# Transformer trunk with modulated feed-forwards, windowed attention, pooling and gated recurrence

A Trainium2 kernel in raw Bass, and a series of changes to it. Each change is traced through the code, then its result is given.

The sync engine loads weight panels into `raw`; the scalar engine copies each to a high part `wh`, Pool subtracts to make the low part `wl`, and the tensor engine runs three matmul passes for each tile. Panels are numbered through the whole trunk, and `hi_done`, `split_ready` and `panel_used` count them from one engine to the next. Activations are split in the same way into `hh`/`hl`, and for the recurrent block into `ch`/`cl` and `yh`/`yl`. The vector and scalar engines evacuate PSUM; in the attention block, on the vector engine, `project` writes `pT`, `vtok`, `kT` and `qT` and counts its work in `proj_done`. Many SBUF regions are reused under several names, so semaphore counts order each reuse between engines.

## The inputs

The reference program's inputs, by name, type and shape:

~~~text
x: float32 [1, 512, 1024]
c: float32 [1, 1024]
ctx: float32 [1, 256, 1024]
c_ctx: float32 [1024]
ada_w: float32 [2, 1024, 9216]
ada_b: float32 [2, 9216]
norm_g: float32 [2, 3, 1024]
ffn_w_gu: float32 [2, 2, 1024, 5632]
ffn_w_down: float32 [2, 2, 2816, 1024]
ab_w_in: float32 [1, 1024, 2048]
ab_w_out: float32 [1, 1024, 1024]
pool_w: float32 [1, 4, 128, 128]
pool_scale: float32 [1, 512]
na_rpb: float32 [1, 8, 15, 31]
rg_w_in: float32 [1, 1024, 2560]
rg_conv_w: float32 [1, 4, 1280]
rg_conv_b: float32 [1, 1280]
rg_gate_w: float32 [1, 2, 2, 10, 128, 128]
rg_gate_b: float32 [1, 2, 2, 1280]
rg_lambda: float32 [1, 2, 1280]
rg_w_out: float32 [1, 1280, 1024]
final_g: float32 [1024]
~~~

## The kernel

This version passes the check below. Parts that the changes do not touch are left out, as marked.

~~~python
from contextlib import ExitStack
import concourse.bass as bass
from concourse import mybir
ALU = mybir.AluOpType
ACT = mybir.ActivationFunctionType
F32 = mybir.dt.float32
F32R = mybir.dt.float32r
AX_X = mybir.AxisListType.X
ds = bass.ds
P = 128
D = 1024
KD = D // P
SEQ = 512
CTX = 256
T = SEQ + CTX
GRID_W = 64
GRID_R = SEQ // GRID_W
DFF = 2816
KF = DFF // P
KC = KF // 2
MODS = 9 * KD
EPS = 1e-6
WINDOWS = (2, 4, 8, 16)
KP = 4
HEADS = 8
DH = 64
NB = 16
SLAB = 32
BLOCKS = GRID_W // NB
RPB_R = 2 * GRID_R - 1
RPB_C = 2 * NB - 1
KR = 10
CONV = 4
RG_C = 8.0
R_ADAB = 0
R_NORM = R_ADAB + 2 * MODS
R_FINAL = R_NORM + 6 * KD
R_PSCALE = R_FINAL + KD
R_CONVW = R_PSCALE + KP
R_CONVB = R_CONVW + CONV * KR
R_GATEB = R_CONVB + KR
R_LAM = R_GATEB + 4 * KR
R_C = R_LAM + 2 * KR
R_CC = R_C + KD
ROWS = R_CC + KD
GROUPS = [(R_C, KD), (R_CC, KD), (R_ADAB, 2 * MODS), (R_NORM, 6 * KD), (R_FINAL, KD), (R_PSCALE, KP),
          (R_CONVW, CONV * KR), (R_CONVB, KR), (R_GATEB, 4 * KR), (R_LAM, 2 * KR)]
ROW_DMAS = sum((r + n - 1) // P - r // P + 1 for r, n in GROUPS)
PAD_X = 8
PAD_C = PAD_X + SEQ + 16
PADW = PAD_C + CTX + 8
TG = PAD_C + CTX - PAD_X
GAP_C = PAD_C - PAD_X
NK = SLAB * GRID_R
SLABS = 2 * BLOCKS
SLAB_AT = [min(max(NB * j - NB // 2, 0), GRID_W - SLAB) for j in range(BLOCKS)]
VARIANT = [0, 1, 1, 2]
SHIFT = [16, 8, 0]
TABLE = 7 * RPB_C + SLAB + 16
SBUF_END = 229344
def trunk(nc, x, c, ctx_in, c_ctx, ada_w, ada_b, norm_g, w_gu, w_down, ab_in, ab_out, pool_w,
# ... lines 62 to 64 left out
    def stage(name, panels, kt):
        first[name] = len(ktiles)
        stages.append(name)
        ktiles.extend([kt] * panels)
    def ffn_stages(f):
        for h in range(2):
            stage(f"gu{f}{h}", 2 * KC, KD)
            stage(f"dn{f}{h}", KD, KC)
# ... lines 73 to 81 left out
    NPANELS = len(ktiles)
# ... lines 83 to 94 left out
    UPD = {}
# ... lines 96 to 99 left out
    NORMS = ["in", "dn01", "about", "dn11", "dn21", "rgout", "dn31"]
    with ExitStack() as stack:
        top = [16512]
        def at(name, shape, dt, where):
            return nc.alloc_sbuf_tensor_at(name, shape, dt, offset=where)
        def size(shape):
            n = 4
            for s in shape[1:]:
                n *= s
            return (n + 31) // 32 * 32
        def sb(name, shape, dt=F32):
            where = top[0]
            top[0] += size(shape)
            return at(name, shape, dt, where)
        def psum(name, shape):
            return stack.enter_context(nc.psum_tensor(name, shape, F32))
        def sem(name):
            return stack.enter_context(nc.semaphore(name))
# ... lines 118 to 145 left out
        sbuf = sb("work_s", [P, 2, T])
        gbuf = sb("work_g", [P, 2, T])
        normed = [sbuf[:, 0, :], sbuf[:, 1, :], gbuf[:, 0, :], gbuf[:, 1, :]]
        acc = sb("sum_sq", [P, T])
        ada_sum = sb("ada_sums", [P, 2, 2 * P])
        def alias(start, end):
            where = [start]
            def take(name, shape, dt=F32):
                a = where[0]
                where[0] += size(shape)
                assert where[0] <= end, (name, where[0], end)
                return at(name, shape, dt, a)
            return take
        pro = alias(h_at, g_at)
        xin = pro("x_rows", [P, T // P, D])
        rowbuf = pro("vector_rows", [P, 3, P])
        ada0_sum = pro("ada_first_sums", [P, 2, 2, ADA0_W])
        ada0 = alias(g_at, g_end)("ada_first", [P, KD, 2 * ADA0 * P])
        att = alias(g_at, g_end)
        vtok = att("v_tokens", [P, T // P, KP * P])
        vslab = att("v_slabs", [P, SLABS, KP * P])
        qT = att("q_t", [P, KP, T])
        kT = att("k_t", [P, KP, T])
        pT = att("p_t", [P, KP, PADW])
        att_f = at("mixed", [P, 2, T], F32, g_at)
        window = at("window", [P, 2, PADW], F32, scr_at)
        prob = at("prob", [P, 2, 512], F32, scr_at)
        prob_t = at("prob_t", [P, 2, 512], F32, scr_at + size([P, 2, 512]))
        att2 = alias(scr_at + size([P, 4, T]), SBUF_END)
        bias = att2("bias", [P, 2, 3, NK])
        table = att2("rpb_table", [P, 2, TABLE])
        mask = att2("mask", [P, 3, NK])
        rowmax = att2("neg_max", [P, 2])
        rowsum = att2("row_sum", [P, 2])
        rowinv = att2("row_inv", [P, 2])
        inv_n = att2("inv_n", [P, NB])
        first_key = att2("first_key", [P, 4])
        poolw = at("pool_weights", [P, KP, P], F32, ada_at)
        key_col = at("key_col", [P, NK], F32, scr_at)
        key_ge = at("key_ge", [P, NK], F32, scr_at + 4 * NK)
        int_n = at("int_n", [P, NK], mybir.dt.int32, scr_at + 8 * NK)
        int_p = at("int_p", [P, 4], mybir.dt.int32, scr_at + 12 * NK)
        rg = alias(g_at, g_end)
        yh = rg("y_hi", [P, KR, SEQ], F32R)
        yl = rg("y_lo", [P, KR, SEQ], F32R)
# ... lines 191 to 231 left out
        ada_landed = sem("ada_landed")
        ada_summed = sem("ada_summed")
        ada0_summed = sem("ada0_summed")
        ada_used = sem("ada_used")
        mods_done = sem("mods_done")
        coef_done = sem("coef_done")
        rows_landed = sem("rows_landed")
        x_landed = sem("x_landed")
        ada0_landed = [sem(f"ada0_landed{i}") for i in range(4)]
        const_done = sem("const_done")
        cols_t = sem("cols_t")
        cols_done = sem("cols_done")
        cvec_done = sem("cvec_done")
        xt_done = sem("xt_done")
        out_t = sem("out_t")
        out_copied = sem("out_copied")
        out_stored = sem("out_stored")
        proj_done = sem("proj_done")
        v_stored = sem("v_stored")
        v_loaded = sem("v_loaded")
        rpb_padded = sem("rpb_padded")
        rpb_opened = sem("rpb_opened")
        table_landed = [sem("table_landed0"), sem("table_landed1")]
        iota_done = sem("iota_done")
        mask_done = sem("mask_done")
        bias_done = sem("bias_done")
        poolw_landed = sem("poolw_landed")
        pooled_done = sem("pooled_done")
        poolmm_done = sem("poolmm_done")
        mixed_done = sem("mixed_done")
        mixed_hi = sem("mixed_hi")
        mixed_split = sem("mixed_split")
        scores_done = sem("scores_done")
        max_done = sem("max_done")
        prob_done = sem("prob_done")
        prob_scaled = sem("prob_scaled")
        turned_done = sem("turned_done")
# ... lines 269 to 291 left out
        def chained(engine, done):
            count = [0]
            def link(instruction):
                instruction.then_inc(done, 1)
                count[0] += 1
                engine.wait_ge(done, count[0])
            return link
        def sums_before(q):
            return (q - ADA0) * (2 * KD)
        def ada_seen(q):
            return q - (ADA0 - 2)
        SPANS = [(0, 0, SEQ), (1, SEQ, T)]
        def norm_tiles(name):
            return (SEQ if name in X_ONLY else T) // P
        def norm_tiles_before(i):
            return sum(norm_tiles(name) for name in NORMS[:i])
        NORM_AT = {name: i for i, name in enumerate(NORMS)}
        SITE = {"dn00": 0, "dn01": 0, "about": 1, "dn10": 2, "dn11": 2, "dn20": 3, "dn21": 3,
                "rgout": 4, "dn30": 5, "dn31": 5}
        X_ONLY = ("rgout", "dn30", "dn31")
        GU_BEFORE = {(f, h): (2 * f + h) * KC for f in range(4) for h in range(2)}
        def shift_tile(site):
            return 3 * KD * site
        def u_panel(n):
            return P_RG if n == 0 else P_RG + 3 * n - 1
        def g_panel(n):
            return P_RG + 1 if n == 0 else P_RG + 3 * n + 1
        def gate_panel(n):
            return min(P_RG + 3 * (n + 1), P_RG + 3 * KR - 1)
        P_AB, P_ABOUT, P_RG, P_RGOUT = first["abin"], first["about"], first["rg"], first["rgout"]
        STEPS = [(h, j) for h in range(HEADS) for j in range(BLOCKS + 2)]
        @block.sync
        def _(sp):
            landed = [0]
            def span(start, n):
                return ds(start if isinstance(start, int) else sp.snap(start), n)
# ... lines 328 to 350 left out
            for i in range(4):
                chunk = slice(i * ADA0_W, (i + 1) * ADA0_W)
                sp.dma_start(ada0[:, :, chunk], w0[:, :, chunk]).then_inc(ada0_landed[i], 16)
            def load(p, par, kt, src):
                if not isinstance(p, int) or p >= 2:
                    sp.wait_ge(split_ready, p - 1)
                sp.dma_start(raw[:, par, 0:kt * P].rearrange("p (k n) -> p k n", n=P), src).then_inc(raw_landed[par], 16)
            def load_ada(q, col, layer):
                w = ada_w[layer].rearrange("(k p) n -> p k n", p=P)[:, :, span(col * (2 * P), 2 * P)]
                if not isinstance(q, int) or q > ADA0:
                    sp.wait_ge(ada_summed, sums_before(q))
                sp.dma_start(ada_raw[:, :, :], w).then_inc(ada_landed, 16)
# ... lines 363 to 370 left out
            def ffn(f):
                layer, which = divmod(f, 2)
                gu = w_gu[layer, which].rearrange("(k p) n -> p k n", p=P)
                dn = w_down[layer, which].rearrange("(k p) n -> p k n", p=P)
                for h in range(2):
                    p0 = first[f"gu{f}{h}"]
                    def gate_up(i, between):
                        load(i * 2 + p0, 0, KD, gu[:, :, span(i * P + h * KC * P, P)])
                        between()
                        load(i * 2 + (p0 + 1), 1, KD, gu[:, :, span(i * P + (DFF + h * KC * P), P)])
                    if p0 == 0:
                        load(0, 0, KD, gu[:, :, 0:P])
                        load(1, 1, KD, gu[:, :, DFF:DFF + P])
                        load_ada(ADA0, ADA0, 0)
                        pad_rpb()
                    with_ada(ada_first.get(f"gu{f}{h}"), int(p0 == 0), KC, gate_up)
                    p0 = first[f"dn{f}{h}"]
                    def down(i, between):
                        for r in range(2):
                            load(i * 2 + (p0 + r), r, KC, dn[:, h * KC:(h + 1) * KC, span(i * (2 * P) + r * P, P)])
                            if r == 0:
                                between()
                    with_ada(ada_first.get(f"dn{f}{h}"), 0, KD // 2, down)
            def pad_rpb():
                flat = rpb.rearrange("o h r c -> o (h r c)")
                n = HEADS * RPB_R * RPB_C
                sp.dma_start(rpb_pad[:, 16:16 + n], flat).then_inc(rpb_padded, 16)
                sp.dma_start(rpb_pad[:, 0:16], flat[:, 0:16]).then_inc(rpb_padded, 16)
                sp.dma_start(rpb_pad[:, 16 + n:32 + n], flat[:, 0:16]).then_inc(rpb_padded, 16)
            def open_rpb():
                sp.wait_ge(rpb_padded, 48)
                for h in range(HEADS):
                    src = bass.AP(tensor=rpb_pad.tensor, offset=h * RPB_R * RPB_C, ap=[[1, NB], [RPB_C, GRID_R], [1, TABLE]])
                    sp.dma_start(rpb_open[h].rearrange("(c r) n -> c r n", r=GRID_R), src).then_inc(rpb_opened, 16)
# ... lines 405 to 407 left out
            for n in range(4):
# ... lines 409 to 412 left out
                with sp.Fori(0, 2) as i:
                    for r in range(2):
                        load(i * 2 + (P_AB + 4 * n + r), r, KD, win[:, :, span(i * (2 * P) + (order[n] * KP + r) * P, P)])
            sp.wait_ge(proj_done, 2 + 8)
            vc = v_cols.rearrange("(c r) n -> r c n", r=GRID_R)
            for r in range(GRID_R):
                sp.dma_start(vc[r], vtok[GRID_W * (r % 2):GRID_W * (r % 2 + 1), r // 2, :]).then_inc(v_stored, 16)
            sp.wait_ge(v_stored, 16 * GRID_R)
            for j in range(BLOCKS):
# ... lines 422 to 439 left out
            DR = KR * P
            def load_u(p, par, n):
                load(p, par, KD, rin[:, :, span(n * P + DR, P)])
            def load_g(p, par, n):
                src = rin[:, :, 0:P] if isinstance(n, int) and n == 0 else rin[:, :, P:DR][:, :, ds((n - 1) * P, P)]
                load(p, par, KD, src)
            def load_gates(p, par, n):
                src = gw[ds(n, 1)].rearrange("o k b j -> (o k) b j")
                load(p, par, 4, src)
# ... lines 449 to 473 left out
        def _(pool):
            nc.gpsimd.memset(ident[:, :], 0.0).then_inc(const_done, 1)
            nc.gpsimd.memset(ones[:, :], 1.0).then_inc(const_done, 1)
            pool.wait_ge(const_done, 1)
            nc.gpsimd.affine_select(out=ident[:, :], in_=ident[:, :], compare_op=ALU.not_equal, fill=1.0, base=0,
                                    pattern=[[-1, P]], channel_multiplier=1).then_inc(const_done, 1)
            def low(p, par, kt):
                pool.wait_ge(hi_done, p + 1)
                nc.gpsimd.tensor_tensor(wl[:, par, 0:kt * P], raw[:, par, 0:kt * P],
                                        wh[:, par, 0:kt * P].bitcast(F32), ALU.subtract).then_inc(split_ready, 1)
            def pairs(p0, start, count, kt):
                with pool.Fori(start, count) as i:
                    for r in range(2):
                        low(i * 2 + (p0 + r), r, kt)
            def norm(name):
                i = NORM_AT[name]
                for k in range(KD):
                    pool.wait_ge(h_hi_done, i * KD + k + 1)
                    nc.gpsimd.tensor_tensor(hl[:, k, 0:SEQ], normed[k % 4][:, 0:SEQ], hh[:, k, 0:SEQ].bitcast(F32),
                                            ALU.subtract).then_inc(h_ready, 1)
            def ffn(f, after):
                low(first[f"gu{f}0"], 0, KD)
                low(first[f"gu{f}0"] + 1, 1, KD)
                norm(after)
                pairs(first[f"gu{f}0"], 1, KC, KD)
                pairs(first[f"dn{f}0"], 0, KD // 2, KC)
                pairs(first[f"gu{f}1"], 0, KC, KD)
                pairs(first[f"dn{f}1"], 0, KD // 2, KC)
# ... lines 502 to 504 left out
            norm("dn01")
            pool.wait_ge(h_ready, (NORM_AT["dn01"] + 1) * KD)
            nc.gpsimd.iota(int_n[:, :], [[1, SLAB], [0, GRID_R]], base=0, channel_multiplier=0).then_inc(iota_done, 1)
            nc.gpsimd.iota(int_p[:, 0:1], [[0, 1]], base=0, channel_multiplier=1).then_inc(iota_done, 1)
            pairs(P_AB, 1, 8, KD)
            for h in range(HEADS):
# ... lines 511 to 517 left out
                for v in range(3):
                    t = bass.AP(tensor=table[:, :, :].tensor, offset=table[:, h % 2, SHIFT[v]:SHIFT[v] + 1].offset,
                                ap=[list(table[:, 0, 0:1].ap[0]), [1, SLAB], [RPB_C, GRID_R]])
                    last = nc.gpsimd.tensor_tensor(bias[:, h % 2, v, :].rearrange("p (c r) -> p c r", r=GRID_R), t,
                                                   mask[:, v, :].rearrange("p (c r) -> p c r", r=GRID_R), ALU.add)
                last.then_inc(bias_done, 1)
            pairs(P_ABOUT, 1, KD // 2, KD)
            ffn(1, "about")
            ffn(2, "dn11")
            low(P_RG, 0, KD)
            low(P_RG + 1, 1, KD)
            norm("dn21")
            def conv_low(n):
                pool.wait_ge(conv_hi, n + 1)
                nc.gpsimd.tensor_tensor(cl[n % 2][:, :], conv[n % 2][:, :], ch[n % 2][:, :].bitcast(F32),
                                        ALU.subtract).then_inc(conv_split, 1)
            def y_low(n):
                pool.wait_ge(y_hi_done, n + 1)
                nc.gpsimd.tensor_tensor(yl[:, n, :], yf[:, :], yh[:, n, :].bitcast(F32),
                                        ALU.subtract).then_inc(y_split, 1)
            conv_low(0)
            for n in range(1, KR):
                p = P_RG + 3 * n - 1
                low(p, (n + 1) % 2, KD)
                low(p + 1, n % 2, 4)
                low(p + 2, (n + 1) % 2, KD)
                if n >= 2:
                    y_low(n - 2)
                conv_low(n)
            low(P_RG + 3 * KR - 1, 1, 4)
            y_low(KR - 2)
            low(P_RGOUT, 0, KR)
            low(P_RGOUT + 1, 1, KR)
            y_low(KR - 1)
            pairs(P_RGOUT, 1, KD // 2, KR)
            ffn(3, "rgout")
        @block.scalar
        def _(act):
            chain = chained(act, act_step)
            def high(p, par=None):
                kt = KD
                if isinstance(p, int):
                    if p >= NPANELS:
                        return
                    par, kt = p % 2, ktiles[p]
                    land = 16 * (p // 2 + 1)
                    if p >= 2:
                        act.wait_ge(panel_used, p - 1)
                    act.wait_ge(raw_landed[par], land)
                nc.scalar.activation(wh[:, par, 0:kt * P], raw[:, par, 0:kt * P], ACT.Copy).then_inc(hi_done, 1)
            def silu(F, p):
                act.wait_ge(panel_used, p + 1)
                act.wait_ge(gate_up_done, F + 1)
                if f_width[0] == T:
                    nc.scalar.activation(sbuf[:, 0, :], pA[:, 0:T], ACT.Silu).then_inc(silu_done, 1)
                else:
                    nc.scalar.activation(sbuf[:, 0, 0:SEQ], pA[:, 0:SEQ], ACT.Silu).then_inc(silu_done, 1)
            f_width = [T]
            def gate_up(f, h):
                f_width[0] = SEQ if f == 3 else T
                p0, F0 = first[f"gu{f}{h}"], GU_BEFORE[f, h]
                with act.Fori(0, KC - 1) as i:
                    silu(i + F0, i * 2 + p0)
                    for r in range(2):
                        act.wait_ge(panel_used, i * 2 + (p0 + r + 1))
                        act.wait_ge(raw_landed[r], i * 16 + 16 * ((p0 + r) // 2 + 2))
                        high(None, r)
# ... lines 585 to 587 left out
            def square(name, k):
                i = NORM_AT[name]
                W = SEQ if name in X_ONLY else T
                act.wait_ge(resid_done, UPD[name] + k + 1)
                if k >= 3:
                    act.wait_ge(sum_done, i * (KD - 1) + k - 2)
                dst = acc if k == 0 else sbuf[:, k % 2, :]
                nc.scalar.activation(dst[:, 0:W], resid[:, k, 0:W], ACT.Square).then_inc(square_done, 1)
            def norm(name):
                i = NORM_AT[name]
                W = SEQ if name in X_ONLY else T
# ... lines 599 to 614 left out
                for k in range(KD):
# ... lines 616 to 622 left out
                    act.wait_ge(mod_done, i * KD + k + 1)
                    nc.scalar.activation(hh[:, k, 0:SEQ], rows[:, 0:SEQ], ACT.Copy).then_inc(h_hi_done, 1)
            def copy_turned(s):
                j, b = STEPS[s][1], s % 2
                W = NK + CTX if j < BLOCKS else CTX
                act.wait_ge(turned_done, s + 1)
                if s >= 2:
                    act.wait_ge(pv_done, s - 1)
                nc.scalar.activation(prob_t[:, b, 0:W], pB[:, b * 512:b * 512 + W], ACT.Copy).then_inc(prob_t_done, 1)
# ... lines 632 to 638 left out
            def ffn(f):
                for h in range(2):
                    gate_up(f, h)
                    outputs(f"dn{f}{h}", first[f"dn{f}{h}"])
                norm(f"dn{f}1")
# ... lines 644 to 657 left out
            for g in range(KP):
# ... lines 659 to 665 left out
                act.wait_ge(mixed_done, g + 1)
                nc.scalar.activation(hh[:, g, :], att_f[:, g % 2, :], ACT.Copy).then_inc(mixed_hi, 1)
            for s, (h, j) in enumerate(STEPS):
                W = NK + CTX if j < BLOCKS else CTX
# ... lines 670 to 682 left out
            def u_rows(n):
                act.wait_ge(panel_used, u_panel(n) + 1)
                if n == 0:
                    act.wait_ge(rg_ready, 1)
# ... lines 687 to 690 left out
            def gelu_rows(n):
                act.wait_ge(panel_used, g_panel(n) + 1)
                if n >= 1:
                    act.wait_ge(gelu_done, n)
                nc.scalar.activation(gel_q[:, :], pB[:, 0:SEQ], ACT.Square, scale=0.044715 ** 0.5).then_inc(gelu_q, 1)
            def gelu_tanh(n):
                act.wait_ge(gelu_z, n + 1)
                nc.scalar.activation(gel_q[:, :], gel_z[:, :], ACT.Tanh, scale=(2 / 3.141592653589793) ** 0.5)\
                    .then_inc(gelu_t, 1)
            def gates(n):
                act.wait_ge(panel_used, gate_panel(n) + 1)
                if n == 0:
                    act.wait_ge(rg_ready, 2)
# ... lines 704 to 746 left out
        def _(dve):
# ... lines 748 to 756 left out
            def coef_g(site):
                t = shift_tile(site) + 2 * KD
                nc.vector.tensor_scalar(mod_g[:, site, :, :], mods[:, t:t + KD, :], 1.0 if site % 3 == 1 else 0.5, None,
                                        ALU.mult).then_inc(coef_done, 1)
# ... lines 761 to 772 left out
            def sum_ada(q):
                dve.wait_ge(ada_landed, (q - (ADA0 - 1)) * 16)
                sum_tiles(lambda k: ada_raw[:, k, :], [ada_sum[:, v, :] for v in range(2)], ada_summed, sums_before(q))
            def take_ada(q):
                dve.wait_ge(ada_used, q - (ADA0 - 2))
                src = pC[:, 0:4].rearrange("p (t v) -> p v t", v=2)
                for v in range(2):
                    last = nc.vector.tensor_tensor(mods[:, ds(q * 2, 2), v], src[:, v, :], cols[:, ds(q * 2, 2)], ALU.add)
                last.then_inc(mods_done, 1)
            def gate_up(f, h):
                W = SEQ if f == 3 else T
                p0, F0 = first[f"gu{f}{h}"], GU_BEFORE[f, h]
                q0 = ada_first.get(f"gu{f}{h}")
                with dve.Fori(0, KC) as i:
                    if q0 is not None:
                        sum_ada(i + q0)
                    dve.wait_ge(silu_done, i + (F0 + 2))
                    dve.wait_ge(panel_used, i * 2 + (p0 + 2))
                    dve.wait_ge(g_split_done, i + (F0 + 1))
                    nc.vector.tensor_tensor(gbuf[:, 0, 0:W], sbuf[:, 0, 0:W], pB[:, 0:W], ALU.mult)\
# ... lines 793 to 802 left out
            def add_square(name, k):
                i = NORM_AT[name]
                W = SEQ if name in X_ONLY else T
# ... lines 806 to 809 left out
            def outputs(name, p0):
# ... lines 811 to 816 left out
                for k in range(KD):
                    if q0 is not None:
                        if k % 2 == 0:
                            sum_ada(q0 + k // 2)
                        else:
                            take_ada(q0 + k // 2)
                    dve.wait_ge(panel_used, p0 + k + 1)
                    ps = pair[k % 2]
                    last = nc.vector.scalar_tensor_tensor(out=resid[:, k, 0:SEQ], in0=ps[:, 0:SEQ],
# ... lines 826 to 836 left out
            def norm(name):
                i = NORM_AT[name]
                W = SEQ if name in X_ONLY or name == "dn31" else T
# ... lines 840 to 852 left out
                if name == "dn01":
                    nc.vector.memset(pT[:, :, 0:PAD_X], 0.0)
                    nc.vector.memset(pT[:, :, PADW - 8:PADW], 0.0).then_inc(proj_done, 1)
                    nc.vector.memset(pT[:, :, PAD_X + SEQ:PAD_C], 0.0).then_inc(proj_done, 1)
                if name == "in":
                    first_ada()
# ... lines 859 to 885 left out
            def context_low(i, k):
                dve.wait_ge(h_hi_done, i * KD + k + 1)
                nc.vector.scalar_tensor_tensor(out=hl[:, k, SEQ:T], in0=normed[k % 4][:, SEQ:T],
                                               scalar=mods[:, shift_tile(i) + k, 1:2],
                                               in1=hh[:, k, SEQ:T].bitcast(F32), op0=ALU.add, op1=ALU.subtract)\
                    .then_inc(h_ctx_ready, 1)
# ... lines 892 to 904 left out
            def copy_out(k):
                dve.wait_ge(out_t, k + 1)
                nc.vector.tensor_copy(xin[:, 0:SEQ // P, k * P:(k + 1) * P],
                                      pair[k % 2][:, 0:SEQ].rearrange("p (t n) -> p t n", n=P)).then_inc(out_copied, 1)
            def ffn(f):
                for h in range(2):
                    gate_up(f, h)
                    outputs(f"dn{f}{h}", first[f"dn{f}{h}"])
                norm(f"dn{f}1")
            dve.wait_ge(cols_t, 1)
            nc.vector.tensor_copy(cols[:, :], pR[:, 0:ROWS]).then_inc(cols_done, 1)
            dve.wait_ge(cols_done, 1)
            nc.vector.tensor_scalar(half_gb[:, :], cols[:, R_GATEB:R_GATEB + 4 * KR], 0.5, None, ALU.mult)\
# ... lines 918 to 923 left out
            for k in range(KD):
                dve.wait_ge(xt_done, k + 1)
                nc.vector.tensor_copy(resid[:, k, :], pair[k % 2][:, 0:T]).then_inc(resid_done, 1)
                if k >= 2:
                    add_square("in", k - 1)
            add_square("in", KD - 1)
            norm("in")
            dve.wait_ge(lam_exp, 2)
            e, z, w = lam_s[:, 1, :], lam_s[:, 3, :], lam_s[:, 0, :]
            chain(nc.vector.tensor_scalar(z, e, 2.0, None, ALU.add))
            chain(nc.vector.reciprocal(w, z))
            chain(nc.vector.tensor_tensor(z, e, w, ALU.mult))
            chain(nc.vector.tensor_tensor(w, z, z, ALU.mult))
            chain(nc.vector.tensor_scalar(e, w, 1.0 / 19, None, ALU.mult))
            for m in range(17, 1, -2):
                chain(nc.vector.scalar_tensor_tensor(out=e, in0=e, scalar=1.0 / m, in1=w, op0=ALU.add, op1=ALU.mult))
            chain(nc.vector.scalar_tensor_tensor(out=e, in0=e, scalar=1.0, in1=z, op0=ALU.add, op1=ALU.mult))
            chain(nc.vector.tensor_scalar(w, lam_s[:, 2, :], 0.0, None, ALU.max))
            chain(nc.vector.scalar_tensor_tensor(out=w, in0=e, scalar=2.0, in1=w, op0=ALU.mult, op1=ALU.add))
            chain(nc.vector.tensor_scalar(rg_scale[:, :], w, -RG_C / 2, None, ALU.mult))
            chain(nc.vector.tensor_scalar(rg_tanh[:, :], w, RG_C / 4, None, ALU.mult))
            ffn(0)
            def column_major(ps):
                return ps[:, 0:SEQ].rearrange("p (r c) -> p c r", c=GRID_W)
            def project(j):
                n, m = divmod(j, KP)
                ps = pair[j % 2]
                dve.wait_ge(panel_used, P_AB + j + 1)
                if n == 0:
                    nc.vector.tensor_copy(pT[:, m, PAD_X:PAD_X + SEQ], ps[:, 0:SEQ])
                    last = nc.vector.tensor_copy(pT[:, m, PAD_C:PAD_C + CTX], ps[:, 512:512 + CTX])
                elif n == 1:
                    last = nc.vector.tensor_copy(vtok[:, :, m * P:(m + 1) * P], ps[:, 0:T].rearrange("p (t n) -> p t n", n=P))
                else:
                    dst, scale = (kT, 1.0) if n == 2 else (qT, DH ** -0.5)
                    to = dst[:, m, 0:SEQ] if n == 2 else dst[:, m, 0:SEQ][:, ::-1]
                    nc.vector.tensor_scalar(to.rearrange("p (c r) -> p c r", r=GRID_R), column_major(ps),
                                            scale, None, ALU.mult)
                    last = nc.vector.tensor_scalar(dst[:, m, SEQ:T], ps[:, 512:512 + CTX], scale, None, ALU.mult)
                last.then_inc(proj_done, 1)
            def masks():
                dve.wait_ge(iota_done, 2)
                chain(nc.vector.tensor_scalar(int_p[:, 1:2], int_p[:, 0:1], 3, None, ALU.arith_shift_right))
                chain(nc.vector.tensor_copy(first_key[:, 3:4], int_p[:, 1:2]))
                chain(nc.vector.tensor_scalar(first_key[:, 1:2], first_key[:, 3:4], -1.0, NB - 1.0, ALU.mult, ALU.add))
                chain(nc.vector.tensor_copy(key_col[:, :], int_n[:, :]))
                chain(nc.vector.tensor_scalar(first_key[:, 0:1], first_key[:, 1:2], -8.0, 0.0, ALU.add, ALU.max))
                chain(nc.vector.tensor_scalar(first_key[:, 2:3], first_key[:, 1:2], 8.0, 16.0, ALU.add, ALU.min))
                for v in range(3):
                    chain(nc.vector.tensor_scalar(key_ge[:, :], key_col[:, :], first_key[:, v:v + 1], None, ALU.is_ge))
                    chain(nc.vector.tensor_scalar(first_key[:, 3:4], first_key[:, v:v + 1], float(NB), None, ALU.add))
# ... lines 975 to 1015 left out
            def normalise(s):
                h, j = STEPS[s]
                W = NK + CTX if j < BLOCKS else CTX
# ... lines 1019 to 1033 left out
            for s, (h, j) in enumerate(STEPS):
                W = NK + CTX if j < BLOCKS else CTX
# ... lines 1036 to 1048 left out
            ffn(2)
            dve.wait_ge(panel_used, P_RG + 1)
            nc.vector.memset(upad[:, :], 0.0).then_inc(rg_ready, 1)
            for d in range(2):
# ... lines 1053 to 1055 left out
            def convolve(n, between=None):
# ... lines 1057 to 1072 left out
                if n >= 2:
                    dve.wait_ge(panel_used, gate_panel(n - 2) + 1)
                nc.vector.tensor_copy(ch[n % 2][:, :], conv[n % 2][:, :]).then_inc(conv_hi, 1)
            def gelu_inner(n):
                dve.wait_ge(gelu_q, n + 1)
                nc.vector.scalar_tensor_tensor(out=gel_z[:, :], in0=gel_q[:, :], scalar=1.0, in1=pB[:, 0:SEQ],
                                               op0=ALU.add, op1=ALU.mult).then_inc(gelu_z, 1)
            def gelu_outer(n):
                dve.wait_ge(gelu_t, n + 1)
                nc.vector.scalar_tensor_tensor(out=gel[:, n % 2, :], in0=gel_q[:, :], scalar=1.0, in1=pB[:, 0:SEQ],
                                               op0=ALU.add, op1=ALU.mult).then_inc(gelu_done, 1)
# ... lines 1084 to 1120 left out
        def _(pe):
            def passes(dst, par, kk, hi, lo, start, stop):
                w1, w2 = wh[:, par, kk * P:(kk + 1) * P], wl[:, par, kk * P:(kk + 1) * P]
                nc.tensor.matmul(dst, w1, hi, start=start, stop=False)
                nc.tensor.matmul(dst, w1, lo, start=False, stop=False)
                return nc.tensor.matmul(dst, w2, hi, start=False, stop=stop)
            def panel(ps, par, kt, hi, lo, W, each=None):
                for k in range(kt):
                    if each:
                        each(k)
                    last = passes(ps[:, 0:SEQ], par, k, hi[:, k, 0:SEQ], lo[:, k, 0:SEQ], k == 0, k == kt - 1)
                    if W == T:
                        last = passes(ps[:, 512:512 + CTX], par, k, hi[:, k, SEQ:T], lo[:, k, SEQ:T], k == 0, k == kt - 1)
                last.then_inc(panel_used, 1)
            def use_ada(q):
                pe.wait_ge(ada_summed, sums_before(q + 1))
# ... lines 1137 to 1141 left out
                last.then_inc(ada_used, 1)
            def after_norm(name):
                i = NORM_AT[name]
                def each(k):
                    pe.wait_ge(h_ready, i * KD + k + 1)
                    if name not in X_ONLY:
                        pe.wait_ge(h_ctx_ready, i * KD + k + 1)
                return each
            def gate_up(f, h, each):
                W = SEQ if f == 3 else T
                p0, F0 = first[f"gu{f}{h}"], GU_BEFORE[f, h]
                q0 = ada_first.get(f"gu{f}{h}")
                with pe.Fori(0, KC) as i:
                    pe.wait_ge(split_ready, i * 2 + (p0 + 1))
                    pe.wait_ge(silu_done, i + (F0 + 1))
                    if h == 1:
                        pe.wait_ge(resid_done, UPD[f"dn{f}0"] + KD - 1)
                    panel(pA, 0, KD, hh, hl, W, each)
                    pe.wait_ge(split_ready, i * 2 + (p0 + 2))
                    pe.wait_ge(gate_up_done, i + (F0 + 1))
                    if h == 1:
# ... lines 1163 to 1166 left out
            def outputs(name, p0, kt, hi, lo, start=0, each=None):
                W = SEQ if name in X_ONLY else T
                q0 = ada_first.get(name)
                with pe.Fori(start, KD // 2) as i:
                    for r in range(2):
                        pe.wait_ge(split_ready, i * 2 + (p0 + r + 1))
                        pe.wait_ge(resid_done, i * 2 + (UPD[name] + r - 1))
                        panel(pair[r], r, kt, hi, lo, W, each)
                        if q0 is not None and r == 0:
                            use_ada(i + q0)
            def norm(name):
                i = NORM_AT[name]
                W = SEQ if name in X_ONLY or name == "dn31" else T
# ... lines 1180 to 1188 left out
            def last_tile(n):
                return lambda k: k == KC - 1 and pe.wait_ge(g_split_done, n)
            def ffn(f, after):
                for h in range(2):
                    gate_up(f, h, after_norm(after) if h == 0 else None)
                    pe.wait_ge(silu_done, GU_BEFORE[f, h] + KC + 1)
                    pe.wait_ge(g_split_done, GU_BEFORE[f, h] + KC)
                    outputs(f"dn{f}{h}", first[f"dn{f}{h}"], KC, gh, gl, 0, last_tile(GU_BEFORE[f, h] + KC + 1))
                norm(f"dn{f}1")
# ... lines 1198 to 1204 left out
            for k in range(KD):
                if k >= 2:
                    pe.wait_ge(resid_done, k - 1)
                for t in range(T // P):
                    last = nc.tensor.transpose(pair[k % 2][:, t * P:(t + 1) * P], xin[:, t, k * P:(k + 1) * P],
                                               ident[:, :])
                last.then_inc(xt_done, 1)
            norm("in")
            pe.wait_ge(silu_done, 1)
            for t in range(ADA0):
                if t % (ADA0 // 2) == 0:
                    pe.wait_ge(ada0_landed[t // (ADA0 // 2)], 16)
                for k in range(KD):
                    nc.tensor.matmul(pC[:, 2 * t:2 * t + 2], ada0[:, k, t * P:(t + 1) * P], cvec[:, k, :],
                                     start=(k == 0), stop=(k == KD - 1))
            for t in range(ADA0, 2 * ADA0):
                half, j = divmod(t - ADA0, ADA0 // 2)
                pe.wait_ge(ada0_summed, 2 * KD * (half + 1))
                for v in range(2):
                    last = nc.tensor.matmul(pC[:, 2 * t + v:2 * t + v + 1], ada0_sum[:, half, v, j * P:(j + 1) * P],
                                            ones[:, 0:1], start=True, stop=True)
            last.then_inc(ada_used, 1)
            pe.wait_ge(cols_done, 1)
            ffn(0, "in")
            def tokens_on_partitions(ps, par):
                for t in range(T // P):
                    for k in range(KD):
                        w1, w2 = wh[:, par, k * P:(k + 1) * P], wl[:, par, k * P:(k + 1) * P]
                        h1, h2 = hh[:, k, t * P:(t + 1) * P], hl[:, k, t * P:(t + 1) * P]
                        dst = ps[:, t * P:(t + 1) * P]
                        nc.tensor.matmul(dst, h1, w1, start=(k == 0), stop=False)
                        nc.tensor.matmul(dst, h1, w2, start=False, stop=False)
                        last = nc.tensor.matmul(dst, h2, w1, start=False, stop=(k == KD - 1))
                last.then_inc(panel_used, 1)
            for n in range(4):
                with pe.Fori(0, 2) as i:
                    for r in range(2):
                        pe.wait_ge(split_ready, i * 2 + (P_AB + 4 * n + r + 1))
                        pe.wait_ge(proj_done, i * 2 + (4 * n + r + 1))
                        if n == 1:
                            tokens_on_partitions(pair[r], r)
                        else:
                            panel(pair[r], r, KD, hh, hl, T, after_norm("dn01") if n == 0 and r == 0 else None)
            pe.wait_ge(poolw_landed, 16)
            for g in range(KP):
                pe.wait_ge(pooled_done, g + 1)
                if g >= 2:
                    pe.wait_ge(mixed_done, g - 1)
                ps = pC if g % 2 == 0 else pR
                nc.tensor.matmul(ps[:, 0:SEQ], poolw[:, g, :], pT[:, g, PAD_X:PAD_X + SEQ], start=True, stop=True)
                nc.tensor.matmul(ps[:, 512:512 + CTX], poolw[:, g, :], pT[:, g, PAD_C:PAD_C + CTX], start=True,
                                 stop=True).then_inc(poolmm_done, 1)
            def scores(s):
                h, j = STEPS[s]
                t, a = divmod(h, 2)
                rows = slice(a * DH, (a + 1) * DH)
                b = s % 2
                if s >= 2:
                    pe.wait_ge(prob_done, s - 1)
                else:
                    pe.wait_ge(proj_done, 2 + 16)
                bank = pA[:, b * 512:(b + 1) * 512]
                if j < BLOCKS:
# ... lines 1268 to 1270 left out
                    k0 = SLAB_AT[j] * GRID_R
                    nc.tensor.matmul(bank[:, 0:NK], q, kT[rows, t, k0:k0 + NK], start=True, stop=False)
                    nc.tensor.matmul(bank[:, 0:NK], ident[:, :], bias[:, h % 2, VARIANT[j], :], start=False, stop=True)
                    last = nc.tensor.matmul(bank[:, NK:NK + CTX], q, kT[rows, t, SEQ:T], start=True, stop=True)
# ... lines 1275 to 1288 left out
            def values(s):
# ... lines 1290 to 1294 left out
                if s == 0:
                    pe.wait_ge(v_loaded, 16 * BLOCKS)
                    pe.wait_ge(mixed_done, KP)
                if j == 0 and a == 0 and t >= 2:
                    pe.wait_ge(mixed_split, KP + t - 1)
                if j < BLOCKS:
                    c0 = (t % 2) * 512 + (BLOCKS - 1 - j) * P
# ... lines 1302 to 1319 left out
            values(n - 1)
            pe.wait_ge(mixed_split, 2 * KP)
            outputs("about", P_ABOUT, KD, hh, hl)
            norm("about")
            ffn(1, "about")
            ffn(2, "dn11")
            def u_rows(p, par, n, each=None):
                pe.wait_ge(split_ready, p + 1)
                if n is not None:
                    pe.wait_ge(u_done, n)
                panel(pA, par, KD, hh, hl, T, each)
            def g_rows(p, par, n):
                pe.wait_ge(split_ready, p + 1)
                if n is not None:
                    pe.wait_ge(gelu_done, n)
                panel(pB, par, KD, hh, hl, SEQ)
            def gates(p, par, b, n, u_read=None):
                pe.wait_ge(split_ready, p + 1)
                pe.wait_ge(conv_split, n + 1)
                for d in range(2):
# ... lines 1340 to 1345 left out
                    for g in range(2):
                        last = passes(cc[:, g * CTX:(g + 1) * CTX], par, 2 * d + g, ch[b][:, GAP_C:TG],
                                      cl[b][:, GAP_C:TG], True, True)
                last.then_inc(panel_used, 1)
            u_rows(P_RG, 0, None, after_norm("dn21"))
            g_rows(P_RG + 1, 1, None)
# ... lines 1352 to 1363 left out
            for r in range(2):
                pe.wait_ge(split_ready, P_RGOUT + r + 1)
                if r == 1:
                    pe.wait_ge(gelu_done, KR)
# ... lines 1368 to 1372 left out
            for r in range(2):
                k = KR - 1
                passes(pair[r][:, 0:SEQ], r, k, yh[:, k, :], yl[:, k, :], False, True).then_inc(panel_used, 1)
            outputs("rgout", P_RGOUT, KR, yh, yl, 1)
            norm("rgout")
# ... lines 1378 to 1386 left out
_INS = ['x', 'c', 'ctx', 'c_ctx', 'ada_w', 'ada_b', 'norm_g', 'ffn_w_gu', 'ffn_w_down', 'ab_w_in', 'ab_w_out', 'pool_w',
        'pool_scale', 'na_rpb', 'rg_w_in', 'rg_conv_w', 'rg_conv_b', 'rg_gate_w', 'rg_gate_b', 'rg_lambda', 'rg_w_out',
        'final_g']
def kernel(**inputs):
# ... lines 1391 to 1395 left out
    for name in _INS:
        a = _np.ascontiguousarray(inputs[name])
        arrays[f"in_{name}_dram"] = a
        args.append(nc.dram_tensor(f"in_{name}_dram", a.shape, F32, kind="ExternalInput").ap())
    args.append(nc.dram_tensor("rpb_padded_dram", (1, 32 + HEADS * RPB_R * RPB_C), F32, kind="Internal").ap())
    args.append(nc.dram_tensor("rpb_opened_dram", (HEADS, P, TABLE), F32, kind="Internal").ap())
    args.append(nc.dram_tensor("v_columns_dram", (SEQ, KP * P), F32, kind="Internal").ap())
    args.append(nc.dram_tensor("out_0_dram", (1, SEQ, D), F32, kind="ExternalOutput").ap())
# ... lines 1404 to 1407 left out
~~~

## The check

Each version is built for the chip and then run in the instruction-level simulator with its race detector on. The run must end, and the outputs must be finite and agree with the reference within bounds. A version can fail by a data race (a PSUM bank conflict among them), a semaphore race, a deadlock, NaN or inf, wrong values, a read of memory that it has not written, or a refusal by the build. The simulator fills memory that was never written with NaN and refuses most reads of bytes that still belong to an earlier tile.

## Change 1, to the kernel above

~~~diff
--- before.py
+++ after.py
@@ -540,6 +540,8 @@
                 p = P_RG + 3 * n - 1
                 low(p, (n + 1) % 2, KD)
                 low(p + 1, n % 2, 4)
+                if n == 1:
+                    conv_low(0)
                 low(p + 2, (n + 1) % 2, KD)
                 if n >= 2:
                     y_low(n - 2)
~~~

The change adds a second call of `conv_low(0)` in the Pool engine's loop at `n == 1`, between two `low` calls, and keeps the call before the loop. Two things are to be checked: whether each value of `conv_split` that `gates` waits for still implies that `cl` of its own `n` is written, and whether every write of `cl[0]` is ordered against the matmuls in `gates` that read it.

Each call of `conv_low` adds 1 to `conv_split`, and `gates` has `pe.wait_ge(conv_split, n + 1)`. Pool's calls now run 0, 0, 1, 2, so the value 2 comes from a second write of `cl[0]`, while `gates` for n = 1 takes it to mean `cl[1]`. The count is one call early from there on, though `gates` at panel P_RG + 6 also waits for `split_ready`, which a `low` call issued after `conv_low(1)` raises.

At `n == 1` the second call waits only for `conv_hi` at 1, which already holds. The two `low` calls before it wait for `hi_done` up to P_RG + 4, and `high` for panel P_RG + 3 waits for `panel_used` at P_RG + 2. That covers `u_rows` and `g_rows` of n = 0, fed by Pool work issued before the first `conv_low(0)`. Gate panel 0 is P_RG + 3, outside that count.

So no wait orders the second write of `cl[0]` after the first, or after the matmuls' reads: a data race. On a chip each Q7 core takes its share in order and repeats the same difference, so the repeated write alone would be harmless.

Verdict: it fails with a data race.

Result: the version failed with a data race.

~~~text
RaceCondition: Single-core race (core 0)
WRITE(conv_lo0_117) without proper synchronization with prior op WRITE(conv_lo0_117) which is Pool instruction #281, but this WRITE is only synchronized with Pool instructions through #280.
Prior Instruction I-1419 :  PL TensorTensor wait:S[conv_hi]>=1 out=[dt.float32r@conv_lo0_117_set:[[784, 128], [1, 784]]] in=[dt.float32@conv0_113_set:[[784, 128], [1, 784]], dt.float32@conv_hi0_115_set:[[784, 128], [1, 784]]] op=AluOpType.subtract  update:S[conv_split]++1
Current Instruction I-1425 :  PL TensorTensor wait:S[conv_hi]>=1 out=[dt.float32r@conv_lo0_117_set:[[784, 128], [1, 784]]] in=[dt.float32@conv0_113_set:[[784, 128], [1, 784]], dt.float32@conv_hi0_115_set:[[784, 128], [1, 784]]] op=AluOpType.subtract  update:S[conv_split]++1
~~~

## Change 2, to the kernel above

~~~diff
--- before.py
+++ after.py
@@ -952,8 +952,6 @@
                 if n == 0:
                     nc.vector.tensor_copy(pT[:, m, PAD_X:PAD_X + SEQ], ps[:, 0:SEQ])
                     last = nc.vector.tensor_copy(pT[:, m, PAD_C:PAD_C + CTX], ps[:, 512:512 + CTX])
-                elif n == 1:
-                    last = nc.vector.tensor_copy(vtok[:, :, m * P:(m + 1) * P], ps[:, 0:T].rearrange("p (t n) -> p t n", n=P))
                 else:
                     dst, scale = (kT, 1.0) if n == 2 else (qT, DH ** -0.5)
                     to = dst[:, m, 0:SEQ] if n == 2 else dst[:, m, 0:SEQ][:, ::-1]
~~~

The change removes the `n == 1` branch of `project`, so that the value panels take the `else` branch that serves the keys and queries. Two things are to be checked: whether the `else` branch's writes for `n == 1` leave `qT` with only the scaled queries when `scores` reads it, and whether `vtok` is fully written before the sync engine's DMAs store it to `v_cols`.

For `n == 1` the `else` branch picks `qT` and writes `dst[:, m, 0:SEQ][:, ::-1]` and `dst[:, m, SEQ:T]`. For `n == 3` the same m writes the same bytes again, after panel j = 12 + m. Before that panel the tensor engine waits for `proj_done` at 13 + m, which is two memsets and the calls j = 0 to 10 + m, so call 4 + m has finished. `scores` waits for 2 + 16, and therefore finds only the scaled queries in `qT`.

After the `else` branch, `project` still ends in `last.then_inc(proj_done, 1)`. After the value panels the count is 2 + 4 + 4 = 10, and `sp.wait_ge(proj_done, 2 + 8)` passes. Eight DMAs then read `vtok` into `v_cols`. The removed line was the copy in `project` that filled `vtok`; `project` now writes `pT`, `qT` and `kT` only.

`vtok` is the first tile taken from `att = alias(g_at, g_end)`, a region that other tiles, `ada0` among them, occupied before it. The DMAs therefore read bytes that still belong to an earlier tile, and the check refuses the read.

Verdict: it reads memory that it has not written, or goes out of bounds.

Result: the version read memory that it had not written, or went out of bounds.

~~~text
RuntimeError: Attempt to read data for sbuf tensor v_tokens_80 (id: 37) accessed memory that's potentially conflicting with
  - g_hi_52 (line 104, 
~~~

## Change 3, to the kernel above

~~~diff
--- before.py
+++ after.py
@@ -169,6 +169,7 @@
         pT = att("p_t", [P, KP, PADW])
         att_f = at("mixed", [P, 2, T], F32, g_at)
         window = at("window", [P, 2, PADW], F32, scr_at)
+        v_rows = gbuf[:, 1, :]
         prob = at("prob", [P, 2, 512], F32, scr_at)
         prob_t = at("prob_t", [P, 2, 512], F32, scr_at + size([P, 2, 512]))
         att2 = alias(scr_at + size([P, 4, T]), SBUF_END)
@@ -247,6 +248,8 @@
         out_copied = sem("out_copied")
         out_stored = sem("out_stored")
         proj_done = sem("proj_done")
+        v_rows_done = sem("v_rows_done")
+        v_turned = sem("v_turned")
         v_stored = sem("v_stored")
         v_loaded = sem("v_loaded")
         rpb_padded = sem("rpb_padded")
@@ -535,11 +538,12 @@
                 pool.wait_ge(y_hi_done, n + 1)
                 nc.gpsimd.tensor_tensor(yl[:, n, :], yf[:, :], yh[:, n, :].bitcast(F32),
                                         ALU.subtract).then_inc(y_split, 1)
-            conv_low(0)
             for n in range(1, KR):
                 p = P_RG + 3 * n - 1
                 low(p, (n + 1) % 2, KD)
                 low(p + 1, n % 2, 4)
+                if n == 1:
+                    conv_low(0)
                 low(p + 2, (n + 1) % 2, KD)
                 if n >= 2:
                     y_low(n - 2)
@@ -945,10 +949,24 @@
             ffn(0)
             def column_major(ps):
                 return ps[:, 0:SEQ].rearrange("p (r c) -> p c r", c=GRID_W)
+            def take_values(m):
+                dve.wait_ge(v_turned, m + 1)
+                ps = pC if m % 2 == 0 else pR
+                nc.vector.tensor_copy(vtok[:, :, m * P:(m + 1) * P], ps[:, 0:T].rearrange("p (t n) -> p t n", n=P))\
+                    .then_inc(proj_done, 1)
             def project(j):
                 n, m = divmod(j, KP)
                 ps = pair[j % 2]
+                if j == 2 * KP:
+                    take_values(KP - 1)
                 dve.wait_ge(panel_used, P_AB + j + 1)
+                if n == 1:
+                    if m >= 1:
+                        dve.wait_ge(v_turned, m)
+                    nc.vector.tensor_copy(v_rows, ps[:, 0:T]).then_inc(v_rows_done, 1)
+                    if m >= 1:
+                        take_values(m - 1)
+                    return
                 if n == 0:
                     nc.vector.tensor_copy(pT[:, m, PAD_X:PAD_X + SEQ], ps[:, 0:SEQ])
                     last = nc.vector.tensor_copy(pT[:, m, PAD_C:PAD_C + CTX], ps[:, 512:512 + CTX])
@@ -1226,25 +1244,32 @@
             last.then_inc(ada_used, 1)
             pe.wait_ge(cols_done, 1)
             ffn(0, "in")
-            def tokens_on_partitions(ps, par):
+            def turn_values(m):
+                pe.wait_ge(v_rows_done, m + 1)
+                if m >= 2:
+                    pe.wait_ge(proj_done, 2 + KP + m - 1)
+                ps = pC if m % 2 == 0 else pR
                 for t in range(T // P):
-                    for k in range(KD):
-                        w1, w2 = wh[:, par, k * P:(k + 1) * P], wl[:, par, k * P:(k + 1) * P]
-                        h1, h2 = hh[:, k, t * P:(t + 1) * P], hl[:, k, t * P:(t + 1) * P]
-                        dst = ps[:, t * P:(t + 1) * P]
-                        nc.tensor.matmul(dst, h1, w1, start=(k == 0), stop=False)
-                        nc.tensor.matmul(dst, h1, w2, start=False, stop=False)
-                        last = nc.tensor.matmul(dst, h2, w1, start=False, stop=(k == KD - 1))
-                last.then_inc(panel_used, 1)
+                    last = nc.tensor.transpose(ps[:, t * P:(t + 1) * P], v_rows[:, t * P:(t + 1) * P], ident[:, :])
+                last.then_inc(v_turned, 1)
             for n in range(4):
+                if n == 1:
+                    for m in range(KP):
+                        pe.wait_ge(split_ready, P_AB + KP + m + 1)
+                        if m < 2:
+                            pe.wait_ge(proj_done, KP + m + 1)
+                        else:
+                            pe.wait_ge(v_rows_done, m - 1)
+                        panel(pair[m % 2], m % 2, KD, hh, hl, T)
+                        if m >= 1:
+                            turn_values(m - 1)
+                    turn_values(KP - 1)
+                    continue
                 with pe.Fori(0, 2) as i:
                     for r in range(2):
                         pe.wait_ge(split_ready, i * 2 + (P_AB + 4 * n + r + 1))
                         pe.wait_ge(proj_done, i * 2 + (4 * n + r + 1))
-                        if n == 1:
-                            tokens_on_partitions(pair[r], r)
-                        else:
-                            panel(pair[r], r, KD, hh, hl, T, after_norm("dn01") if n == 0 and r == 0 else None)
+                        panel(pair[r], r, KD, hh, hl, T, after_norm("dn01") if n == 0 and r == 0 else None)
             pe.wait_ge(poolw_landed, 16)
             for g in range(KP):
                 pe.wait_ge(pooled_done, g + 1)
~~~

The change computes the value panels with `panel`, copies them to `v_rows`, and transposes them through `pC` and `pR` into `vtok`; it also moves `conv_low(0)` into the loop. Two things are to be checked: whether all readers of `normed[3]` finish before `project` writes `v_rows`, and whether waits on `proj_done`, `v_rows_done` and `v_turned` protect `pair`, `pC` and `pR` without a circular wait.

`v_rows` is `gbuf[:, 1, :]`, the same bytes as `normed[3]`. Pool's `norm("dn01")` reads them after `h_hi_done`, which the scalar engine's copy into `hh` raises, and adds to `h_ready`; `context_low` reads them and adds to `h_ctx_ready`. The first panel's `after_norm("dn01")` waits for both up to 8 + 8 = 16. `project` first writes `v_rows` after `panel_used` reaches P_AB + 5, so those reads have finished.

Value panels 0 and 1 wait for `proj_done` 5 and 6: two memsets and three or four evacuations of `pair`. Panels 2 and 3 wait for `v_rows_done` 1 and 2, the copies out of the same `pair` half. Transposes 2 and 3 wait for `proj_done` 7 and 8, given by `take_values(0)` and `take_values(1)`, which emptied `pC` and `pR`. Transposes 0 and 1 follow copies that come after `norm("dn01")` and after the reads of `pC` by `take_ada` in `ffn(0)`. The pooling matmuls reuse `pC` and `pR` after panel 15's wait for `proj_done` at 16, past all four takes. Copy m into `v_rows`, from m = 1 on, waits for `v_turned` at m.

Every such wait names an earlier m, and `turn_values(m - 1)` needs besides only the copy of panel m - 1, a panel already issued, so no circle closes. Four takes bring `proj_done` to 10, before the writes of project 8, so `sp.wait_ge(proj_done, 2 + 8)` still means that `vtok` is full. `conv_low(0)` still makes the first `conv_split` increment, behind `low` calls whose `high` needs `panel_used` only to P_RG + 2.

Verdict: it passes the check.

Result: the version passed the check.
